# A change to a kernel

A Trainium2 kernel in raw Bass. Each change is traced through the code before it is run; then its result is given, and at the end why.

## The inputs

From the reference program:

~~~python
D_MODEL = 1024
BATCH = 1
SEQ = 256
DEPTH = 2
GRID_W = 64
CTX_LEN = 256
N_MOD = 6
NORM_EPS = 1e-6
NEG_INF = -1e30
ROPE_BASE = 10000.0
Q_BLOCK = 128
A_HEAD_DIM = 64
A_HEADS = D_MODEL // (2 * A_HEAD_DIM)
A_WIDTH = A_HEADS * A_HEAD_DIM
WIN_ROWS_MAX = 8
WIN_COLS = 16
B_WIDTH = D_MODEL // 2
B_CONV = 31
C_WIDTH = D_MODEL // 2
C_CONV = 3
D_QK_DIM = 64
D_V_DIM = 2 * D_QK_DIM
D_HEADS = D_MODEL // (4 * D_QK_DIM)
D_QK_COLS = D_HEADS * 2 * D_QK_DIM
D_WIDTH = D_HEADS * D_V_DIM
EVEN_IN = 3 * A_WIDTH + 2 * B_WIDTH
EVEN_OUT = A_WIDTH + B_WIDTH
ODD_IN = 3 * C_WIDTH + 2 * D_QK_COLS + D_WIDTH
ODD_OUT = C_WIDTH + D_WIDTH
N_GROUPS = 4
EXPERTS_PER_GROUP = 8
N_EXPERTS = N_GROUPS * EXPERTS_PER_GROUP
TOP_K = 2
D_EXPERT = D_MODEL // 4
N_EVEN = (DEPTH + 1) // 2
N_ODD = DEPTH // 2
kernel_name = "hybrid_natten_conformer_shortconv_diffattn_hmoe_dit"
_drawn_inputs = setup_inputs
def setup_inputs(seed: int = 0) -> dict:
    key = jax.random.key(seed)
    ks = iter(jax.random.split(key, 32))
    def nrm(shape, scale):
        return jax.random.normal(next(ks), shape, jnp.float32) * scale
    return {
        "x": nrm((BATCH, SEQ, D_MODEL), 1.0),
        "c": nrm((BATCH, D_MODEL), 1.0),
        "ctx": nrm((BATCH, CTX_LEN, D_MODEL), 1.0),
        "c_ctx": nrm((D_MODEL,), 1.0),
        "w_mod": nrm((DEPTH, D_MODEL, N_MOD * D_MODEL), D_MODEL ** -0.5),
        "b_mod": nrm((DEPTH, N_MOD * D_MODEL), 0.02),
        "norm_mix": 1.0 + nrm((DEPTH, D_MODEL), 0.05),
        "norm_ffn": 1.0 + nrm((DEPTH, D_MODEL), 0.05),
        "norm_final": 1.0 + nrm((D_MODEL,), 0.05),
        "even_w_in": nrm((N_EVEN, D_MODEL, EVEN_IN), D_MODEL ** -0.5),
        "even_w_out": nrm((N_EVEN, EVEN_OUT, D_MODEL), EVEN_OUT ** -0.5),
        "even_rpb": nrm((N_EVEN, A_HEADS, 2 * WIN_ROWS_MAX - 1, 2 * WIN_COLS - 1), 0.02),
        "even_dw": nrm((N_EVEN, B_CONV, B_WIDTH), B_CONV ** -0.5),
        "even_dw_b": nrm((N_EVEN, B_WIDTH), 0.01),
        "even_ln_g": 1.0 + nrm((N_EVEN, B_WIDTH), 0.05),
        "even_ln_b": nrm((N_EVEN, B_WIDTH), 0.01),
        "odd_w_in": nrm((N_ODD, D_MODEL, ODD_IN), D_MODEL ** -0.5),
        "odd_w_out": nrm((N_ODD, ODD_OUT, D_MODEL), ODD_OUT ** -0.5),
        "odd_conv": nrm((N_ODD, C_CONV, C_WIDTH), C_CONV ** -0.5),
        "odd_lambda": nrm((N_ODD, 4, D_QK_DIM), 0.1),
        "odd_subln": 1.0 + nrm((N_ODD, D_V_DIM), 0.05),
        "moe_wg": nrm((DEPTH, D_MODEL, N_GROUPS), D_MODEL ** -0.5),
        "moe_bg": nrm((DEPTH, N_GROUPS), 0.01),
        "moe_we": nrm((DEPTH, D_MODEL, N_EXPERTS), D_MODEL ** -0.5),
        "moe_be": nrm((DEPTH, N_EXPERTS), 0.01),
        "moe_w1": nrm((DEPTH, N_EXPERTS, D_MODEL, D_EXPERT), D_MODEL ** -0.5),
        "moe_w3": nrm((DEPTH, N_EXPERTS, D_MODEL, D_EXPERT), D_MODEL ** -0.5),
        "moe_w2": nrm((DEPTH, N_EXPERTS, D_EXPERT, D_MODEL), D_EXPERT ** -0.5),
    }
def setup_inputs(seed=0):
    import zlib
    import numpy as np
    out = dict(_drawn_inputs(seed))
    spreads = {}
    factors = {'even_rpb': 3.094, 'odd_subln': 2.754}
    for name, (base, spread) in spreads.items():
        noise = np.random.default_rng([zlib.crc32(name.encode()), seed]).standard_normal(out[name].shape)
        drawn = base * np.exp(spread * noise) if base else spread * noise
        out[name] = jnp.asarray(drawn.astype(out[name].dtype))
    for name, factor in factors.items():
        out[name] = (out[name] * factor).astype(out[name].dtype)
    return out
~~~

## The kernel

This version passes the check below. Parts that the changes do not touch are left out, as marked.

~~~python
from contextlib import ExitStack
import numpy as np
import concourse.bass as bass
from concourse import mybir
F32 = mybir.dt.float32
I32 = mybir.dt.int32
F16 = mybir.dt.float16
ALU = mybir.AluOpType
ACT = mybir.ActivationFunctionType
AX = mybir.AxisListType
P = 128
D = 1024
# ... lines 13 to 15 left out
NCH = D // P
GRID_W = 64
# ... lines 18 to 20 left out
A_HEADS = 8
# ... lines 22 to 25 left out
LAM_INIT = 0.8 - 0.6 * float(np.exp(-0.3))
GROUPS = 4
PER_GROUP = 8
EXPERTS = GROUPS * PER_GROUP
BLK = 256
RING = 12
SLOT = NCH * BLK
PER_LOOP = 4
CAP = 64
NBLK = TOK // CAP
SKIP = 2048
MOD_PER_LAYER = 6
BANKS = 8
C_ID, C_SWAP, C_TRI, C_ONE, C_REV, C_IOTA, C_VAL, C_POW, C_OFF = 0, 128, 256, 384, 512, 640, 704, 720, 752
# ... lines 40 to 42 left out
def constants():
# ... lines 44 to 63 left out
    place = np.stack([t // GRID_W, t % GRID_W]).astype(np.float32)
# ... lines 65 to 70 left out
UNITS = 2 * A_HEADS
# ... lines 72 to 77 left out
NORM_ORDER = [(1, 0, 3, 2), (3, 2, 1, 0), (1, 0, 3, 2), (1, 0), (1, 0)]
# ... lines 79 to 81 left out
def psum_plan():
    jobs = []
    def add(name, who, wide=1):
        jobs.append((name, who, wide))
# ... lines 86 to 121 left out
    for i, (what, b, _) in list(enumerate(EVEN_BLOCKS))[2:]:
# ... lines 123 to 129 left out
    for n in range(UNITS):
# ... lines 131 to 139 left out
        if n in COL_AFTER:
            add(("col",) + COL_AFTER[n], "dve")
    add(("OC", 3), "act")
    add(("mean",), "dve")
# ... lines 144 to 149 stand in the diff
    transposed(1, 3, 2)
    norm_and_logits(0, (3, 2))
# ... lines 152 to 159 stand in the diff
    def conv_halves(k):
# ... lines 161 to 196 left out
    plan, drained, last_of_bank, at = {}, {"act": 0, "dve": 0}, {}, 0
# ... lines 198 to 207 left out
def slots_before():
    at, n = {}, 0
    even = []
    for i in range(len(EVEN_BLOCKS)):
        even.append((("in0", i), 1))
# ... lines 213 to 235 stand in the diff
    plan = psum_plan()
    at = slots_before()
    ctx = ExitStack()
    with ctx:
        def sb(name, shape, dt=F32):
            return ctx.enter_context(nc.sbuf_tensor(name, shape, dt))
        def sem(name):
            return ctx.enter_context(nc.semaphore(name))
        X = sb("X", [P, 4, D])
        ring = sb("ring", [P, RING, SLOT])
        RH = sb("RH", [P, 4096])
# ... lines 247 to 254 stand in the diff
        craw = sb("craw", [P, 2, NCH])
# ... lines 256 to 266 stand in the diff
        ps = ctx.enter_context(nc.psum_tensor("ps", [P, BANKS, 512], F32))
        ident = const[:, C_ID:C_ID + P]
        swap = const[:, C_SWAP:C_SWAP + P]
        reverse = const[:, C_REV:C_REV + P]
        ones = const[:, C_ONE:C_ONE + P]
        iota = const[:, C_IOTA:C_IOTA + CAP]
# ... lines 273 to 285 left out
        GF = modrow[:, 0:4, :].rearrange("p v n -> p (v n)")
        chan_rows = RAB[:, 0:512]
        V = RAB[:, 0:2048].rearrange("p (t d) -> p t d", t=4)
        Y = RAB[:, 2048:4096].rearrange("p (c t) -> p c t", c=4)
        DP = RAB[:, 2048:4096].rearrange("p (n k) -> p n k", n=4)
        Z = RM[:, :].rearrange("p (c s t) -> p c s t", c=4, s=2)
        SQ = RM[:, 0:2048].rearrange("p (c t) -> p c t", c=4)
        SG = PR
# ... lines 294 to 305 stand in the diff
        XGX, YSX = RH[:, 3072:3584], RH[:, 3584:4096]
        XT = RT[:, 0:1024].rearrange("p (b j a s) -> p b j a s", b=2, j=4, a=2)
        XTX = RT[:, 1024:1536].rearrange("p (j a s) -> p j a s", j=4, a=2)
        SA = RT[0:CAP, 1536:2048].rearrange("p (b f) -> p b f", b=2)
        HID = RT[0:CAP, 2048:2560].rearrange("p (b f) -> p b f", b=2)
# ... lines 311 to 325 left out
        lam = small[:, 116:124]
        subln = small[:, 124:125]
        sublns = small[:, 125:126]
# ... lines 329 to 331 left out
        topw = small[:, 152:160].rearrange("p (t k) -> p t k", t=4)
# ... lines 333 to 336 left out
        def temp(at, *shape):
            n = int(np.prod(shape))
            names = "abcd"[:len(shape)]
            return RM[:, at:at + n].rearrange(f"p ({' '.join(names)}) -> p {' '.join(names)}",
                                              **{k: v for k, v in zip(names, shape)})
        logits = temp(0, 4, GROUPS + EXPERTS)
        chosen = RM[:, 144:208].bitcast(F16).rearrange("p (t e) -> p t e", t=4)
        first_choice, second_choice = temp(272, 4, EXPERTS), temp(400, 4, EXPERTS)
        masked, cand = temp(528, 4, EXPERTS), temp(656, 4, EXPERTS)
        choices, ranked = temp(272, 2, 4, EXPERTS), temp(528, 2, 4, EXPERTS)
        gcand, ghot = temp(912, 4, GROUPS), temp(928, 4, GROUPS)
        rarg = temp(960, 5, 4)
# ... lines 349 to 355 stand in the diff
        rows_of = PR[:, 1, 0:256].bitcast(F16).rearrange("p (n v e) -> p n v e", n=8, v=2)
        psum_full = sem("psum_full")
        act_drained = sem("act_drained")
# ... lines 359 to 365 stand in the diff
            sem(n) for n in ("ld_const", "ld_x", "ld_ctx", "ld_c", "ld_bmod", "ld_rows", "ld_grow",
                             "ld_lam", "ld_rot", "ld_final"))
# ... lines 368 to 374 left out
        x_normed = sem("x_normed")
# ... lines 376 to 381 left out
        ld_bias1 = {v: sem(f"ld_bias1_{v}") for v in range(MOD_PER_LAYER)}
        bias_ready = sem("bias_ready")
        max_ready = sem("max_ready")
# ... lines 385 to 390 left out
        h_stored = sem("h_stored")
        router_exp = sem("router_exp")
        router_max = sem("router_max")
# ... lines 394 to 400 stand in the diff
        xT_full, xT_ready = sem("xT_full"), sem("xT_ready")
# ... lines 402 to 414 left out
        lam_sums, lam_exp, lam_ready = sem("lam_sums"), sem("lam_exp"), sem("lam_ready")
# ... lines 416 to 428 left out
        h_before = [sum(norm_tiles[:k]) for k in range(6)]
        xu_mix = [8, 8 + 4 + 4]
        xu_moe = [8 + 4, 8 + 4 + 4 + 2]
        def hT_drained(eng, k):
            last = NORM_ORDER[k][-1]
            drained(eng, "hT", k, last, 0)
            drained(eng, "hT", k, last, 1)
# ... lines 436 to 439 left out
        def full(eng, *name):
            eng.wait_ge(psum_full, plan[name]["full"])
            return bank_of(name)
# ... lines 443 to 448 stand in the diff
            word = eng.value_load(extra_i[0:1, l, i:i + 1] if isinstance(i, int) else
                                  extra_i[0:1, l, bass.ds(i, 1)], min_val=0, max_val=4095)
            return [(word >> (3 * q)) & 7 for q in range(PER_LOOP)]
        def load_gate(eng, l, v):
            streams = (LATENT, CONTEXT)[:2 - l]
            eng.wait_ge(gate_stored[l, v], 16 * len(streams))
            for s in streams:
                eng.dma_start(G[:, s, :], gate_row[l, v][s:s + 1, :].broadcast_to([P, D])).then_inc(ld_gate[l, v], 16)
        def bias_row(eng, v):
            bias = A["b_mod"][1].rearrange("(v j n) -> v j n", j=4, n=BLK)
            for s in (LATENT, CONTEXT):
                eng.dma_start(modrow[s:P:32, v, :], bias[v]).then_inc(ld_bias1[v], 16)
                if v in (1, 4):
                    name = "norm_mix" if v == 1 else "norm_ffn"
                    eng.dma_start(grow[s:P:32, v // 4, :],
                                  A[name][1].rearrange("(j n) -> j n", n=BLK)).then_inc(ld_bias1[v], 16)
        def store_gate(eng, l, v):
            for s in (LATENT, CONTEXT)[:2 - l]:
                eng.dma_start(gate_row[l, v][s, :].rearrange("(j n) -> j n", n=BLK),
                              modrow[s:P:32, v, :]).then_inc(gate_stored[l, v], 16)
        def position_bias(eng, h):
            rpb = A["even_rpb"]
            rows, cols = rpb.shape[2:]
            for half, row in ((0, 5), (1, 4)):
                src = bass.AP(rpb.tensor, (h * rows + row) * cols + WIN_COLS - GRID_W,
                              [[1, GRID_W], [cols, 6], [1, GRID_W]])
                eng.dma_start(BIAS[64 * half:64 * half + 64, h % 4, :, :], src).then_inc(
                    ld_bias[h % 4], 16)
        def router_weights(eng, l):
            for a in (0, 1):
                half = slice(512 * a, 512 * (a + 1))
                eng.dma_start(WR[:, 4 * a:4 * a + 4, 0:GROUPS],
                              A["moe_wg"][l, half, :].rearrange("(c p) n -> p c n", p=P)).then_inc(ld_router[l], 16)
# ... lines 482 to 487 left out
        def chained(eng, semaphore):
            count = [0]
            def step(ins, wait=True):
                count[0] += 1
                ins.then_inc(semaphore, 1)
                if wait:
                    eng.wait_ge(semaphore, count[0])
# ... lines 495 to 498 left out
        def _(sp):
            sp.dma_start(const[:, :], A["consts"]).then_inc(ld_const, 16)
            slots_filled = [0]
            def load(halves):
                n = slots_filled[0]
                if n >= RING:
                    sp.wait_ge(ring_free, n - RING + 1)
                for dst, src in halves(ring[:, n % RING, :]):
                    sp.dma_start(dst, src).then_inc(landed[n % RING], 16)
# ... lines 508 to 526 left out
            def experts(l):
                base = at[f"moe{l}"]
                assert slots_filled[0] == base
                def weight(slot, landing, i, q, k):
                    e = i * PER_LOOP + q
                    one = slice(e, e + 1) if isinstance(e, int) else bass.ds(e, 1)
                    w = A[("moe_w1", "moe_w3", "moe_w2")[k]][l, one, :, :]
                    for a in (0, 1):
                        if k < 2:
                            src = w[:, 512 * a:512 * (a + 1), :].rearrange("e (p j) n -> p (e j n)", j=4)
                        else:
# ... lines 538 to 582 stand in the diff
            modulation(0, (1,))
            for i, (_, _, b) in enumerate(EVEN_BLOCKS):
                columns(A["even_w_in"][0], b, rows="tiles")
                if i == 0:
                    modulation(0, (0,))
                if i == 5:
                    drained(sp, "col", 0, 0)
                    bias_row(sp, 0)
                    bias_row(sp, 1)
# ... lines 592 to 594 left out
                    modulation(MOD_BEHIND[i][0], MOD_BEHIND[i][1:])
# ... lines 596 to 601 stand in the diff
            modulation(1, (0,))
            sp.wait_ge(max_ready, 2)
            for h in (4, 5):
                position_bias(sp, h)
            sp.wait_ge(gate_stored[0, 2], 32)
            bias_row(sp, 2)
            modulation(1, (1,))
            drained(sp, "col", 0, 3)
            bias_row(sp, 3)
            modulation(1, (3,))
            sp.wait_ge(max_ready, 6)
            for h in (6, 7):
                position_bias(sp, h)
            drained(sp, "col", 0, 4)
            bias_row(sp, 4)
            drained(sp, "mod", 0, 5)
# ... lines 618 to 630 stand in the diff
                    modulation(1, (5,))
# ... lines 632 to 641 left out
        def _(pe):
# ... lines 643 to 652 left out
            def free(k):
                free_due[0] += k
# ... lines 655 to 658 left out
            def slot(n):
                pe.wait_ge(landed[n % RING], 32 * (n // RING + 1))
# ... lines 661 to 679 left out
            def columns_of(l, v):
                bank = open_bank("col", l, v)
                if v in (1, 4):
                    pe.wait_ge(row_scale, 2 * l + (1 if v == 1 else 2))
                else:
                    drained(pe, "mod", l, v)
                pick = ident.rearrange("p (j k) -> p j k", j=4)[:, :, 0:2]
                for hf in (0, 1):
                    mm = pe.matmul(bank[:, 8 * hf:8 * hf + 8].rearrange("p (j s) -> p j s", j=4),
                                   modrow[:, v, P * hf:P * (hf + 1)], pick, start=True, stop=True)
                    freed(mm)
                close(mm)
# ... lines 692 to 769 left out
            def ranks(l):
                T = tiles_of[l]
                bank = open_bank("rank", l)
                pe.wait_ge(one_hot, l + 1)
                M, tri, every = chosen, zero_one[:, 0, :], zero_one[:, 1, :]
# ... lines 775 to 784 left out
            def slot_rows(l, part):
                T = tiles_of[l]
                n_blocks = T * P // CAP
# ... lines 788 to 801 left out
            def experts(l):
                n0, base = EXPERTS * l, at[f"moe{l}"]
# ... lines 804 to 806 left out
                def T(i, q, start=False):
                    n, b = i * PER_LOOP + (n0 + q), q % 2
                    pe.wait_ge(gathered[q % 4], (i + ((n0 + q) // 4 + 1)) * 16)
                    if not start:
                        pe.wait_ge(xT_ready, n - 1)
                    for j in range(4):
                        mm = pe.transpose(ps[:, b, P * j:P * (j + 1)], XG[:, q % 4, j:512:4], ident)
                        if j == 0:
# ... lines 815 to 826 stand in the diff
                def U(i, q, start=False):
# ... lines 828 to 862 left out
                def more(i, q, count):
                    w = [weight(i, q, k, wait=False) for k in (0, 1)]
                    bank = ps[:, 7, :]
                    with pe.If(count > 0):
                        with pe.Fori(0, count):
# ... lines 868 to 878 left out
                            for f in (0, 1):
                                mm = pe.transpose(bank[:, CAP * f:CAP * (f + 1)], HIDX[:, f:BLK:2],
                                                  ident[0:CAP, 0:CAP])
                            mm.then_inc(x_hidT_full, 1)
# ... lines 883 to 890 stand in the diff
                    Hd(i, q - 1)
                    U(i, q)
                    more(i, q, count)
                    used(i, q, (0, 1))
                    Dn(i, q - 1)
                    used(i, q - 1, (2,))
# ... lines 897 to 904 left out
                pe.wait_ge(extra_ready, l + 1)
                c = extra_counts(pe, l, 0)
                more(0, 0, c[0])
# ... lines 908 to 914 stand in the diff
                c = extra_counts(pe, l, LAST_GROUP)
                for q in range(PER_LOOP):
                    step(LAST_GROUP, q, c[q], ahead=(q < PER_LOOP - 1))
                Hd(LAST_GROUP, PER_LOOP - 1)
                Dn(LAST_GROUP, PER_LOOP - 1)
                used(LAST_GROUP, PER_LOOP - 1, (2,))
                pe.wait_ge(y_ready, n0 + EXPERTS)
# ... lines 922 to 1043 left out
                mm = pe.matmul(bank, ones, Y[:, ct, :], start=(ct == 0), stop=(ct == 3))
            close(mm)
# ... lines 1046 to 1051 stand in the diff
                mm = pe.matmul(bank, ones, SQ[:, ct, :], start=(ct == 0), stop=(ct == 3))
            close(mm)
# ... lines 1054 to 1116 left out
            def projected(what, b):
                w = slot(in1[what, b])
                tok = SEQ if what == "dq" else TOK
                for ft in (0, 1):
                    bank = open_bank(what, b, ft)
                    first = b == 0 and ft == 0
# ... lines 1123 to 1132 left out
            def conv_halves(n):
                for what, b, ft in CONV_WITH[n]:
                    w = slot(in1[what, b])
                    bank = open_bank(what, b, ft)
# ... lines 1137 to 1144 stand in the diff
            stream_T(CONTEXT)
# ... lines 1146 to 1200 left out
        def _(act):
# ... lines 1202 to 1220 left out
            def norm_tile(k, i):
                T = norm_tiles[k]
# ... lines 1223 to 1231 left out
            def squares_of(l, t, h):
                T, part = tiles_of[l], sumsq_parts[:, l, t, :]
                place = NORM_ORDER[1 + 2 * l].index(t)
# ... lines 1235 to 1489 left out
            for b in (0, 1):
                for f in (0, 1):
                    bank = full(act, "dv", b, f)
                    drain(V[:, 2 * f:2 * f + 2, BLK * b:BLK * (b + 1)], bank.rearrange("p (t n) -> p t n", t=2))
# ... lines 1494 to 1511 left out
            for g in (0, 1):
                drain(dT[:, 2 * g:2 * g + 2, :], full(act, "DT", g).rearrange("p (h q) -> p h q", h=2), ACT.Identity, scale=sublns)
            for h in (0, 1):
                squares_of(1, 1, h)
# ... lines 1516 to 1522 stand in the diff
            for i, t in enumerate(TILE_ORDER[2]):
                act.wait_ge(final_ready, i + 1)
                act.dma_start(A["out"][0, P * t:P * (t + 1), :], H[:, t, :]).then_inc(stored, 16)
        @block.vector
        def _(dve):
# ... lines 1528 to 1533 left out
            step(dve.tensor_copy(zero_one[:, 0, :], const[:, C_TRI:C_TRI + P]), wait=False)
            step(dve.tensor_copy(zero_one[:, 1, :], ones))
            def modulation(l, v):
# ... lines 1537 to 1542 left out
                if v in (1, 4):
                    drained(dve, "mod", l, v)
                    dve.scalar_tensor_tensor(out=modrow[:, v, :], in0=modrow[:, v, :], scalar=1.0,
                                             in1=grow[:, v // 4, :], op0=ALU.add, op1=ALU.mult).then_inc(row_scale, 1)
            def normed_tile(k, t):
                dve.wait_ge(norm_root, h_before[k] + NORM_ORDER[k].index(t) + 1)
                step(dve.reciprocal(rstd[:, k, t:t + 1], root[:, k, t:t + 1]))
                dve.tensor_scalar(H[:, t, :], X[:, t, :], rstd[:, k, t:t + 1], None, ALU.mult).then_inc(x_normed, 1)
            def final_tile(t):
                dve.wait_ge(norm_root, h_before[4] + NORM_ORDER[4].index(t) + 1)
                step(dve.reciprocal(rstd[:, 4, t:t + 1], root[:, 4, t:t + 1]))
                dve.wait_ge(ld_final, 16)
# ... lines 1555 to 1599 left out
            def first_of(best, hot, ts):
                n = ts.stop - ts.start
                c, every = cand[:, ts, :], [P, n, EXPERTS]
# ... lines 1603 to 1630 left out
            def route(l):
                T = tiles_of[l]
# ... lines 1633 to 1636 left out
                dve.tensor_tensor(rarg[:, 4, 0:T], emax2[:, 0:T], emax[:, 0:T], ALU.subtract).then_inc(router_max, 1)
                for k in (0, 1):
                    step(dve.tensor_tensor(rows_of[:, k * T:(k + 1) * T, :, :],
                                           choices[:, k, 0:T, :].unsqueeze(2).broadcast_to([P, T, 2, EXPERTS]),
                                           const[:, C_VAL + 8 * k:C_VAL + 8 * k + 2 * T].rearrange("p (t v) -> p t v", v=2)
                                           .unsqueeze(3).broadcast_to([P, T, 2, EXPERTS]), ALU.mult), wait=False)
                bank = full(dve, "rank", l)
                step(dve.tensor_tensor(ranked[:, :, 0:T, :], choices[:, :, 0:T, :],
                                       bank[:, 0:EXPERTS * T].rearrange("p (t e) -> p t e", t=T).unsqueeze(1)
                                       .broadcast_to([P, 2, T, EXPERTS]), ALU.mult), wait=False)
# ... lines 1647 to 1649 left out
                n_blocks = T * P // CAP
# ... lines 1651 to 1660 left out
                done(dve.tensor_scalar(idx[:, 0, :, :].rearrange("p v e -> p (v e)"), bank[:, 0:2 * EXPERTS],
                                       const[:, C_OFF:C_OFF + 1], None, ALU.add))
                for b in range(2, n_blocks):
# ... lines 1664 to 1688 stand in the diff
                n0 = EXPERTS * l
                def hidden(i, q):
                    n, b = i * PER_LOOP + (n0 + q), q % 2
                    dve.wait_ge(gate_ready, n + 1)
                    dve.tensor_tensor(HID[:, b, :], SA[:, b, :], ps[CAP:P, 2 + b, 0:BLK], ALU.mult).then_inc(hid_ready, 1)
# ... lines 1694 to 1698 left out
                def more(q, count):
                    bank = ps[:, 7, :]
                    with dve.If(count > 0):
                        with dve.Fori(0, count):
# ... lines 1703 to 1705 left out
                            dve.tensor_tensor(HIDX, SAX, bank[CAP:P, 0:BLK], ALU.mult).then_inc(x_hid_ready, 1)
# ... lines 1707 to 1713 left out
                dve.wait_ge(extra_ready, l + 1)
# ... lines 1715 to 1745 left out
            def columns_of(l, v):
                done(dve.tensor_copy(cols[:, 2 * l + v // 3, v % 3, :, :, :].rearrange("p h j s -> p (h j s)"),
                                     full(dve, "col", l, v)[:, 0:16]))
# ... lines 1749 to 1791 left out
            def maxima(n):
                ft, qt = n // 4, n % 4
                bank = full(dve, "S", n)
                if n >= 1:
                    dve.wait_ge(max_ready, n)
# ... lines 1797 to 1802 left out
                dve.tensor_scalar(nmax[:, 2 * n:2 * n + 2], small[:, 96:98], -1.0, None, ALU.mult).then_inc(max_ready, 1)
            def normalise(n):
# ... lines 1805 to 1809 left out
                step(dve.tensor_scalar(probs[:, 0, :], probs[:, 0, :], rsum[:, 0:1], None, ALU.mult), wait=False)
# ... lines 1811 to 1814 left out
            for n in range(UNITS):
# ... lines 1816 to 1821 left out
                if n in COL_AFTER:
                    columns_of(*COL_AFTER[n])
            bank = full(dve, "mean")
            for ct in range(4):
                ins = dve.scalar_tensor_tensor(out=Y[:, ct, :], in0=bank, scalar=-1.0 / 512, in1=Y[:, ct, :],
# ... lines 1827 to 1835 stand in the diff
                dve.tensor_tensor(Y[:, ct, :], Y[:, ct, :], SD, ALU.mult).then_inc(ln_scaled, 1)
            dve.wait_ge(ln_scaled, 4)
# ... lines 1838 to 1849 stand in the diff
                gated_half(0, 1, h)
            modulated(0, 3)
            modulated(0, 2)
            normed_tile(1, 1)
# ... lines 1854 to 1861 stand in the diff
            stream_T(LATENT)
# ... lines 1863 to 1870 left out
            dve.wait_ge(ld_rot, 16)
            stream_T(CONTEXT)
            def diff_maxima(n):
                banks = [full(dve, "DS", n, m) for m in (0, 1)]
                for m in (0, 1):
                    step(dve.tensor_reduce((m1, m2)[m], banks[m], AX.X, ALU.max), wait=False)
                step.sync()
                dve.tensor_scalar(nmax[:, 2 * n:2 * n + 2], small[:, 96:98], -1.0, None, ALU.mult).then_inc(max_ready, 1)
                dve.wait_ge(max_ready, UNITS + n + 1)
            def diff_normalise(n):
                drained(dve, "DS", n, 1)
                if n >= 1:
                    dve.wait_ge(probs_ready, UNITS + n)
                k, first, second = 2 * (n % 4), DP[:, 2 * (n % 2), :], DP[:, 2 * (n % 2) + 1, :]
                step(dve.reciprocal(rsum[:, 0:2], sums[:, k:k + 2]))
                step(dve.tensor_tensor(rsum[:, 2:3], rsum[:, 1:2], lam[:, 5:6], ALU.mult), wait=False)
# ... lines 1887 to 1953 left out
        def _(pool):
# ... lines 1955 to 1975 left out
            def experts(l):
# ... lines 1977 to 1983 left out
                def gather(i, q):
                    n = i * PER_LOOP + (n0 + q)
                    pool.wait_ge(xT_full, n - 3)
                    e = i * PER_LOOP + q
                    col = idx[:, 0, 0, e:e + 1] if isinstance(e, int) else idx[:, 0, 0, bass.ds(e, 1)]
                    pool.tensor_copy(GIDX[q % 4], col).then_inc(gidx_ready, 1)
                    pool.wait_ge(gidx_ready, n + 1 - PER_LOOP * (l + 1))
                    pool.sem_inc(pool_passed, 1)
                    pool.indirect_dma_start(out=XG[:, q % 4, :], out_offset=None, in_=hrow[l],
                                            in_offset=bass.IndirectOffsetOnAxis(ap=GIDX[q % 4], axis=0),
                                            bounds_check=2 * tokens[l] - 1, oob_is_err=False).then_inc(gathered[q % 4], 16)
                def scatter(i, q):
# ... lines 1996 to 1998 left out
                    col = idx[:, 0, 1, e:e + 1] if isinstance(e, int) else idx[:, 0, 1, bass.ds(e, 1)]
# ... lines 2000 to 2035 left out
                def ahead(i, q, count):
                    with pool.If(count > 0):
                        fetch(i * PER_LOOP + q, 0)
                def more(i, q, count):
                    with pool.If(count > 0):
                        with pool.If(count > 1):
                            with pool.Fori(0, count - 1) as k:
                                finish()
# ... lines 2044 to 2056 stand in the diff
                    first_gather(q)
                pool.wait_ge(extra_ready, l + 1)
                counts = extra_counts(pool, l, 0)
                ahead(0, 0, counts[0])
# ... lines 2061 to 2070 left out
                for b in (0, 1):
                    pool.wait_ge(scattered[b], 16 * (n0 + EXPERTS) // 2)
# ... lines 2073 to 2089 left out
def kernel(**inputs):
# ... lines 2091 to 2093 left out
    consts, rotary = constants()
# ... lines 2095 to 2103 left out
~~~

## The check

Each version is built for the chip and then run in the instruction-level simulator with its race detector on. The run must end, and the outputs must be finite and agree with the reference within bounds. A version can fail by a data race, a semaphore race, a deadlock, NaN or inf, wrong values, a read of memory that it has not written, or a refusal by the build. The simulator fills memory that was never written with NaN and refuses most reads of bytes that still belong to an earlier tile.

## Change 1, to the kernel above

~~~diff
--- before.py
+++ after.py
@@ -144,6 +144,8 @@
     add(("mod", 1, 2), "dve")
     add(("col", 1, 1), "dve")
     add(("col", 1, 0), "dve")
+    add(("col", 1, 4), "dve")
+    add(("col", 1, 3), "dve")
     add(("var",), "act")
     for t in (3, 2, 1):
         mixed(0, t)
@@ -152,8 +154,6 @@
     add(("rank", 0), "dve")
     add(("slots", 0, 0), "dve")
     add(("slots", 0, 1), "dve")
-    add(("col", 1, 4), "dve")
-    add(("col", 1, 3), "dve")
     def stream(s):
         for i in range(4):
             add(("xT", s, i), "act" if i % 2 else "dve")
@@ -213,23 +213,26 @@
         if i in MOD_BEHIND:
             even.append((("mod",) + MOD_BEHIND[i], 4))
     for name, slots in (("mod01", 4), even[0], ("mod00", 4), *even[1:], ("mod", 4 * len(MOD_ORDER)), ("mod12", 4),
-                        ("out0", 4), ("moe0", MOE_SLOTS), ("in1", 6), ("mod15", 4), ("conv1", 6), ("out1", 4),
-                        ("moe1", MOE_SLOTS)):
+                        ("out0", 4), ("moe0", MOE_SLOTS[0]), ("in1", 6), ("mod15", 4), ("conv1", 6), ("out1", 4),
+                        ("moe1", MOE_SLOTS[1])):
         at[name] = n
         n += slots
     return at
-SPARE = {(3, 0): 0, (3, 1): 1, (2, 2): 2}
-HELD = [(1, 2), (3, 0), (3, 1)]
-MOE_SLOTS = 3 * EXPERTS - len(SPARE)
-FIRST = {(0, 0): 0, (0, 1): 1, (1, 0): 2, (1, 1): 3, (0, 2): 4, (2, 0): 5, (2, 1): 6, (1, 2): 7, (3, 2): 10}
+SPARE = {0: {(1, 2): 3, (2, 2): 0, (4, 2): 4, (5, 2): 1, (7, 2): 2, (8, 2): 5},
+         1: {(1, 2): 6, (3, 2): 4, (4, 2): 0, (6, 2): 1, (7, 2): 3, (9, 2): 2, (11, 0): 5}}
+MOE_SLOTS = [3 * EXPERTS - len(SPARE[l]) for l in (0, 1)]
 LAST_GROUP = EXPERTS // PER_LOOP - 1
-def ring_place(base, i, q, k):
-    if isinstance(i, int) and i == 0 and (q, k) in FIRST:
-        return base + FIRST[q, k]
-    if k < 2:
-        return base + 3 * q - 4 + k
-    final = isinstance(i, int) and (i, q) == (LAST_GROUP, PER_LOOP - 1)
-    return base + 3 * q + 1 - (2 if final else 0)
+PEELED = 3
+def order_of_use():
+    for e in range(EXPERTS):
+        yield from ((e, 0), (e, 1))
+        if e:
+            yield e - 1, 2
+    yield EXPERTS - 1, 2
+IN_RING = {l: [w for w in order_of_use() if w not in SPARE[l]] for l in (0, 1)}
+def ring_place(l, i, q, k):
+    g = i if isinstance(i, int) else PEELED
+    return IN_RING[l].index((PER_LOOP * g + q, k)) - RING * g
 ODD_BLOCKS = [("dq", 0, 6), ("dq", 1, 7), ("dk", 0, 8), ("dk", 1, 9), ("dv", 0, 10), ("dv", 1, 11),
               ("cc", 0, 2), ("cu", 0, 4), ("cb", 0, 0), ("cc", 1, 3), ("cu", 1, 5), ("cb", 1, 1)]
 def trunk(nc, A):
@@ -247,8 +250,8 @@
         RT = sb("RT", [P, 4096])
         RAB = sb("RAB", [P, 4096])
         G = sb("G", [P, 2, D])
-        modrow = sb("modrow", [P, MOD_PER_LAYER, BLK])
-        grow = sb("grow", [P, 2, BLK])
+        mod_rows = sb("mod_rows", [P, MOD_PER_LAYER + 2, BLK])
+        modrow, grow = mod_rows[:, 0:MOD_PER_LAYER, :], mod_rows[:, MOD_PER_LAYER:, :]
         const = sb("const", [P, C_END])
         csilu = sb("csilu", [P, NCH, 32])
         zero_one = sb("zero_one", [P, 2, P], F16)
@@ -256,11 +259,11 @@
         WR = sb("WR", [P, NCH, 64])
         RB = sb("RB", [P, GROUPS + EXPERTS])
         RM = sb("RM", [P, 2288])
-        BIAS = sb("BIAS", [P, 4, 6, 64])
+        BIASF = sb("BIAS", [P, SLOT])
         PR = sb("PR", [P, 2, 512])
         chan = sb("chan", [P, 4, 40])
         cols = sb("cols", [P, 4, 2, 2, 4, 2])
-        small = sb("small", [P, 256])
+        small = sb("small", [P, 216])
         idx = sb("idx", [P, NBLK, 2, EXPERTS], I32)
         sidx = sb("sidx_all", [P, 24], I32)
         extra_i = sb("extra_i", [1, 2, EXPERTS // PER_LOOP], I32)
@@ -294,12 +297,14 @@
         SD = PR[:, 0, :]
         CU = RM[:, 0:4 * (SEQ + 2)].rearrange("p (c t) -> p c t", c=4)
         CC = RM[:, 1032:1032 + 1024].rearrange("p (c t) -> p c t", c=4)
-        BIASF = BIAS[:, :, :, :].rearrange("p h j k -> p (h j k)")
-        LAMROW, LAM_JUNK = BIASF[:, 512:768], BIASF[:, 768:896].rearrange("p (i n) -> p i n", i=2)
+        BIAS = BIASF[:, 0:1536].rearrange("p (h j k) -> p h j k", h=4, j=6)
+        LAMROW, LAM_JUNK = BIASF[:, 1536:1792], BIASF[:, 1792:1920].rearrange("p (i n) -> p i n", i=2)
         COS, SIN = BIASF[:, 0:SEQ], BIASF[:, SEQ:2 * SEQ]
         CV = BIASF[:, 512:1536].rearrange("p (c t) -> p c t", c=4)
         OD = PR[:, :, :].rearrange("p a b -> p (a b)").rearrange("p (n d) -> p n d", n=8)
-        spare = [RAB[:, 0:2048], RAB[:, 2048:4096], G[:, :, :].rearrange("p s d -> p (s d)")]
+        spare = [RAB[:, 0:2048], RAB[:, 2048:4096], G[:, :, :].rearrange("p s d -> p (s d)"), BIASF[:, :],
+                 mod_rows[:, :, :].rearrange("p v n -> p (v n)"), RM[:, 0:SLOT],
+                 X[:, 2:4, :].rearrange("p t d -> p (t d)")]
         back = [RT[:, 0:2048], RT[:, 2048:4096], RAB[:, 0:2048], RAB[:, 2048:4096]]
         XG = RH[:, 0:2048].rearrange("p (b d) -> p b d", b=4)
         YS = RH[:, 2048:3072].rearrange("p (b d) -> p b d", b=2)
@@ -349,7 +354,7 @@
         rexp = temp(980, 5, 4)
         gmax, emax, emax2, least, gsum = [temp(1000 + 4 * i, 4) for i in range(5)]
         rank_of = temp(1020, 8)
-        count, blocks, packed = temp(1032, EXPERTS), temp(1064, EXPERTS), temp(1096, EXPERTS)
+        count = temp(1032, EXPERTS)
         words = temp(1128, EXPERTS // PER_LOOP)
         at_slot = RM[:, 1136:1648].bitcast(F16).rearrange("p (b n s) -> p b n s", b=2, n=8)
         LT = RM[:, 1648:2160].rearrange("p (t n) -> p t n", t=4)
@@ -359,7 +364,7 @@
         dve_drained = sem("dve_drained")
         landed = [sem(f"landed{i}") for i in range(RING)]
         ring_free = sem("ring_free")
-        spare_landed = [sem(f"spare_landed{k}") for k in range(3)]
+        spare_landed = [sem(f"spare_landed{k}") for k in range(len(spare))]
         gate_stored = {(l, v): sem(f"gate_stored{l}{v}") for l in (0, 1) for v in (2, 5)}
         ld_gate = {(l, v): sem(f"ld_gate{l}{v}") for l in (0, 1) for v in (2, 5)}
         ld_const, ld_x, ld_ctx, ld_c, ld_bmod, ld_rows, ld_grow, ld_lam, ld_rot, ld_final = (
@@ -394,7 +399,7 @@
         one_hot = sem("one_hot")
         slot_hot = sem("slot_hot")
         slot_used = sem("slot_used")
-        extra_ready = sem("extra_ready")
+        extra_ready, routed = sem("extra_ready"), sem("routed")
         gidx_ready, sidx_ready = sem("gidx_ready"), sem("sidx_ready")
         gathered = [sem(f"gathered{i}") for i in range(4)]
         scattered = [sem(f"scattered{i}") for i in range(2)]
@@ -443,6 +448,8 @@
         def drained(eng, *name):
             job = plan[name]
             eng.wait_ge(act_drained if job["who"] == "act" else dve_drained, job["drained"])
+        def spare_filled(l, n):
+            return 32 * sum(n in SPARE[m].values() for m in range(l + 1))
         def job_after(i, q, k):
             return (i, q + k) if q + k < PER_LOOP else (i + 1, q + k - PER_LOOP)
         def extra_counts(eng, l, i):
@@ -538,45 +545,73 @@
                             src = w.rearrange("e (p f) n -> p f (e n)", p=P)[:, a, :]
                         sp.dma_start(slot[:, 1024 * a:1024 * (a + 1)], src).then_inc(landing, 16)
                 def in_ring(i, q, k):
-                    s = ring_place(base, i, q, k)
+                    s = base + ring_place(l, i, q, k)
                     sp.wait_ge(ring_free, i * RING + (s - RING + 1))
                     weight(ring[:, s % RING, :], landed[s % RING], i, q, k)
-                def in_spare(k):
-                    q = 2 if k == 2 else 3
-                    weight(spare[k], spare_landed[k], 0, q, k)
-                for q, k in ((0, 0), (0, 1), (1, 0), (1, 1)):
-                    in_ring(0, q, k)
+                def next_in_ring(n):
+                    for _ in range(n):
+                        e, k = next(ahead)
+                        in_ring(e // PER_LOOP, e % PER_LOOP, k)
+                def in_spare(n):
+                    (e, k), = [w for w, place in SPARE[l].items() if place == n]
+                    weight(spare[n], spare_landed[n], e // PER_LOOP, e % PER_LOOP, k)
+                ahead = iter(IN_RING[l])
                 if l == 0:
+                    next_in_ring(4)
+                    sp.wait_ge(lam_sums, 1)
+                    in_spare(3)
                     drained(sp, "OC", 3)
                     in_spare(0)
-                for q, k in ((0, 2), (2, 0), (2, 1), (1, 2)):
-                    in_ring(0, q, k)
-                if l == 0:
+                    next_in_ring(4)
+                    drained(sp, "col", 1, 3)
+                    sp.wait_ge(gate_stored[1, 2], 16)
+                    in_spare(4)
+                    next_in_ring(2)
                     full(sp, "out", 0, 0, 1)
+                    in_spare(1)
+                    drained(sp, "out", 0, 0, 1)
+                    in_spare(2)
                 else:
+                    next_in_ring(2)
+                    sp.wait_ge(x_normed, h_before[3])
+                    in_spare(6)
+                    next_in_ring(4)
+                    sp.wait_ge(gate_stored[1, 5], 16)
+                    in_spare(4)
+                    next_in_ring(2)
                     full(sp, "DO", 2 * D_HEADS - 1)
                     in_spare(0)
-                in_spare(1)
-                drained(sp, "out", l, 0, 1)
-                in_spare(2)
-                in_ring(1, 0, 0)
-                sp.wait_ge(gathered[1], 16 * (EXPERTS // PER_LOOP * l + 1))
-                in_ring(1, 0, 1)
-                in_ring(0, 3, 2)
-                in_ring(1, 1, 0)
-                in_ring(1, 1, 1)
-                in_ring(1, 0, 2)
-                for q in (2, 3):
-                    in_ring(1, q, 0)
-                    in_ring(1, q, 1)
-                    in_ring(1, q - 1, 2)
-                with sp.Fori(2, LAST_GROUP + 1) as i:
+                    in_spare(1)
+                    full(sp, "DT", 1)
+                    in_spare(3)
+                    next_in_ring(2)
+                    drained(sp, "out", 1, 0, 1)
+                    in_spare(2)
+                    next_in_ring(1)
+                if l == 0:
+                    sp.wait_ge(gathered[1], 16)
+                    next_in_ring(2)
+                else:
+                    sp.wait_ge(h_stored, 16 * 6)
+                    next_in_ring(1)
+                    sp.wait_ge(gathered[1], 16 * (EXPERTS // PER_LOOP + 1))
+                sp.wait_ge(routed, l + 1)
+                in_spare(5)
+                for e, k in ahead:
+                    if e < PER_LOOP * PEELED and (e, k) != (PER_LOOP * PEELED - 1, 2):
+                        in_ring(e // PER_LOOP, e % PER_LOOP, k)
+                with sp.Fori(PEELED, LAST_GROUP + 1) as i:
                     for q in range(PER_LOOP):
                         in_ring(i, q, 0)
                         in_ring(i, q, 1)
                         in_ring(i, q - 1, 2)
                 in_ring(LAST_GROUP, PER_LOOP - 1, 2)
-                slots_filled[0] += MOE_SLOTS
+                slots_filled[0] += MOE_SLOTS[l]
+                if l == 0:
+                    bias_row(sp, 5)
+                    sp.dma_start(BIASF[:, 0:512], A["rotary"]).then_inc(ld_rot, 16)
+                else:
+                    sp.dma_start(GF, A["norm_final"].rearrange("(o d) -> o d", o=1).broadcast_to([P, D])).then_inc(ld_final, 16)
                 load_gate(sp, l, 5)
             sp.dma_start(X[:, 0:2, :], A["x"][0].rearrange("(t p) d -> p t d", p=P)).then_inc(ld_x, 16)
             sp.dma_start(X[:, 2:4, :], A["ctx"][0].rearrange("(t p) d -> p t d", p=P)).then_inc(ld_ctx, 16)
@@ -596,6 +631,7 @@
             modulation(0, (4,))
             router_weights(sp, 0)
             sp.dma_start(subln, A["odd_subln"].rearrange("o p -> p o")).then_inc(ld_lam, 16)
+            sp.dma_start(LAMROW, A["odd_lambda"].rearrange("o a b -> o (a b)").broadcast_to([P, 256])).then_inc(ld_lam, 16)
             drained(sp, "mod", 0, 2)
             store_gate(sp, 0, 2)
             modulation(0, (5,))
@@ -618,13 +654,8 @@
             store_gate(sp, 0, 5)
             modulation(1, (4,))
             modulation(1, (2,))
-            sp.wait_ge(gate_stored[0, 5], 32)
-            bias_row(sp, 5)
             for b in range(4):
                 columns(A["even_w_out"][0], b, rows="tiles")
-            sp.wait_ge(max_ready, UNITS)
-            sp.dma_start(LAMROW, A["odd_lambda"].rearrange("o a b -> o (a b)").broadcast_to([P, 256])).then_inc(ld_lam, 16)
-            sp.dma_start(BIASF[:, 0:512], A["rotary"]).then_inc(ld_rot, 16)
             experts(0)
             for i, (_, _, b) in enumerate(ODD_BLOCKS):
                 if i == 6:
@@ -815,12 +846,12 @@
                             freed(mm)
                     mm.then_inc(xT_full, 1)
                 def weight(i, q, k, wait=True):
-                    if isinstance(i, int) and i == 0 and (q, k) in SPARE:
-                        n = SPARE[q, k]
+                    if isinstance(i, int) and (PER_LOOP * i + q, k) in SPARE[l]:
+                        n = SPARE[l][PER_LOOP * i + q, k]
                         if wait:
-                            pe.wait_ge(spare_landed[n], 32 * (l + 1))
+                            pe.wait_ge(spare_landed[n], spare_filled(l, n))
                         return spare[n]
-                    s = ring_place(base, i, q, k)
+                    s = base + ring_place(l, i, q, k)
                     if wait:
                         pe.wait_ge(landed[s % RING], (i + (s // RING + 1)) * 32)
                     return ring[:, s % RING, :]
@@ -883,8 +914,7 @@
                             pe.wait_ge(x_hidT_ready, x)
                             down(weight(i, q, 2), lambda f: HTX[:, f, :], bank).then_inc(x_y_full, 1)
                 def used(i, q, ks):
-                    first = isinstance(i, int) and i == 0
-                    free(sum(not (first and (q, k) in HELD) for k in ks))
+                    free(sum(not isinstance(i, int) or (PER_LOOP * i + q, k) not in SPARE[l] for k in ks))
                 def step(i, q, count, ahead=True):
                     if ahead:
                         T(*job_after(i, q, 1))
@@ -908,7 +938,11 @@
                 used(0, 0, (0, 1))
                 for q in range(1, PER_LOOP):
                     step(0, q, c[q])
-                with pe.Fori(1, LAST_GROUP) as i:
+                for i in range(1, PEELED):
+                    c = extra_counts(pe, l, i)
+                    for q in range(PER_LOOP):
+                        step(i, q, c[q])
+                with pe.Fori(PEELED, LAST_GROUP) as i:
                     c = extra_counts(pe, l, i)
                     for q in range(PER_LOOP):
                         step(i, q, c[q])
@@ -1046,6 +1080,8 @@
             modulation(1, 2, at["mod12"])
             columns_of(1, 1)
             columns_of(1, 0)
+            columns_of(1, 4)
+            columns_of(1, 3)
             bank = open_bank("var")
             for ct in range(4):
                 pe.wait_ge(squared, ct + 1)
@@ -1137,8 +1173,6 @@
                     close(by_feature(bank[:, 0:SEQ], w, ft, hT[:, :, 0:SEQ]))
                     if ft == 1:
                         free(1)
-            columns_of(1, 4)
-            columns_of(1, 3)
             stream_T(LATENT)
             for b in (0, 1):
                 projected("dq", b)
@@ -1516,7 +1550,6 @@
             norm_and_logits(1, ())
             router_exps(1)
             table(ACT.Silu)
-            act.dma_start(GF, A["norm_final"].rearrange("(o d) -> o d", o=1).broadcast_to([P, D])).then_inc(ld_final, 16)
             experts(1)
             outputs_back(1)
             combine_pair(1, 0)
@@ -1664,25 +1697,27 @@
                     if b >= 3:
                         dve.wait_ge(slot_used, (0, NBLK - 2)[l] + b - 2)
                     hot(b)
-                dve.wait_ge(router_exp, l + 1)
-                step(dve.tensor_reduce(gsum[:, 0:T], rexp[:, 0:T, :], AX.X, ALU.add))
-                step(dve.scalar_tensor_tensor(out=gsum[:, 0:T], in0=rexp[:, 4, 0:T], scalar=1.0, in1=gsum[:, 0:T],
-                                              op0=ALU.add, op1=ALU.mult))
-                step(dve.reciprocal(topw[:, 0:T, 0], gsum[:, 0:T]))
-                step(dve.tensor_tensor(topw[:, 0:T, 1], rexp[:, 4, 0:T], topw[:, 0:T, 0], ALU.mult))
+                over = temp(528, EXPERTS, n_blocks - 1)[0:1, :, :]
+                every = [1, EXPERTS, n_blocks - 1]
                 drained(dve, "rank", l)
-                step(dve.tensor_scalar(blocks[0:1, :], count[0:1, :], float(CAP), None, ALU.is_gt))
-                for b in range(2, n_blocks):
-                    step(dve.scalar_tensor_tensor(out=blocks[0:1, :], in0=count[0:1, :], scalar=float(CAP * b),
-                                                  in1=blocks[0:1, :], op0=ALU.is_gt, op1=ALU.add))
-                step(dve.tensor_tensor(packed[0:1, :], blocks[0:1, :], const[0:1, C_POW:C_POW + EXPERTS], ALU.mult))
-                step(dve.tensor_reduce(words[0:1, :], packed[0:1, :].rearrange("p (w e) -> p w e", e=PER_LOOP), AX.X, ALU.add))
+                step(dve.scalar_tensor_tensor(out=over, in0=count[0:1, :].unsqueeze(2).broadcast_to(every), scalar=1.0 / CAP,
+                                              in1=iota[0:1, 1:n_blocks].unsqueeze(1).broadcast_to(every),
+                                              op0=ALU.mult, op1=ALU.is_gt))
+                step(dve.tensor_tensor(over, over, const[0:1, C_POW:C_POW + EXPERTS].unsqueeze(2).broadcast_to(every), ALU.mult))
+                step(dve.tensor_reduce(words[0:1, :], over.rearrange("p (w q) b -> p w (q b)", q=PER_LOOP), AX.X, ALU.add))
                 bank = full(dve, "slots", l, 1)
                 done(dve.tensor_scalar(idx[:, 1:n_blocks, :, :].rearrange("p b v e -> p (b v e)"),
                                        bank[:, 0:2 * EXPERTS * (n_blocks - 1)],
                                        const[:, C_OFF:C_OFF + 1], None, ALU.add))
                 drained(dve, "slots", l, 1)
                 dve.tensor_copy(extra_i[0:1, l, :], words[0:1, :]).then_inc(extra_ready, 1)
+                dve.wait_ge(router_exp, l + 1)
+                step(dve.tensor_reduce(gsum[:, 0:T], rexp[:, 0:T, :], AX.X, ALU.add))
+                step(dve.scalar_tensor_tensor(out=gsum[:, 0:T], in0=rexp[:, 4, 0:T], scalar=1.0, in1=gsum[:, 0:T],
+                                              op0=ALU.add, op1=ALU.mult))
+                step(dve.reciprocal(topw[:, 0:T, 0], gsum[:, 0:T]))
+                dve.wait_ge(extra_ready, l + 1)
+                dve.tensor_tensor(topw[:, 0:T, 1], rexp[:, 4, 0:T], topw[:, 0:T, 0], ALU.mult).then_inc(routed, 1)
             extras = dve.alloc_register("dve_extras")
             dve.reg_mov(extras, 0)
             def experts(l):
@@ -1827,9 +1862,17 @@
                                                op0=ALU.mult, op1=ALU.add)
                 ins.then_inc(centred, 1)
             done(dve.tensor_copy(m1, bank[:, 0:1]))
+            dve.wait_ge(ld_lam, 32)
+            for i in (0, 1):
+                step(dve.tensor_tensor_reduce(LAM_JUNK[:, i, :], LAMROW[:, 128 * i:128 * i + 64],
+                                              LAMROW[:, 128 * i + 64:128 * i + 128], 1.0, 0.0, ALU.mult, ALU.add,
+                                              lam[:, i:i + 1]), wait=False)
+            dve.tensor_scalar(sublns, subln, 1.0 - LAM_INIT, None, ALU.mult).then_inc(lam_sums, 1)
             modulation(1, 2)
             columns_of(1, 1)
             columns_of(1, 0)
+            columns_of(1, 4)
+            columns_of(1, 3)
             drained(dve, "var")
             step(dve.reciprocal(SD, SD))
             for ct in range(4):
@@ -1838,12 +1881,6 @@
             for t in (3, 2):
                 for h in (0, 1):
                     gated_half(0, t, h)
-            dve.wait_ge(ld_lam, 32)
-            for i in (0, 1):
-                step(dve.tensor_tensor_reduce(LAM_JUNK[:, i, :], LAMROW[:, 128 * i:128 * i + 64],
-                                              LAMROW[:, 128 * i + 64:128 * i + 128], 1.0, 0.0, ALU.mult, ALU.add,
-                                              lam[:, i:i + 1]), wait=False)
-            dve.tensor_scalar(sublns, subln, 1.0 - LAM_INIT, None, ALU.mult).then_inc(lam_sums, 1)
             for t in (3, 2):
                 normed_tile(1, t)
             for h in (0, 1):
@@ -1854,8 +1891,6 @@
             norm_and_logits(0, (3, 2))
             route(0)
             experts(0)
-            columns_of(1, 4)
-            columns_of(1, 3)
             combine_pair(0, 0)
             for t in (1, 0):
                 normed_tile(2, t)
@@ -2044,13 +2079,13 @@
                                 fetch(i * PER_LOOP + q, k + 1)
                         finish()
                 def one(i, q, counts, last=False, first=False):
-                    if not last:
-                        gather(i + 1, q)
                     more(i, q, counts[q])
                     if q + 1 < PER_LOOP:
                         ahead(i, q + 1, counts[q + 1])
                     elif not last:
                         ahead(i + 1, 0, extra_counts(pool, l, i + 1)[0])
+                    if not last:
+                        gather(i + 1, q)
                     if not first:
                         scatter(i, q - 1)
                 for q in range(PER_LOOP):
~~~

### Trace

1. The diff in order:
- `psum_plan`, PE and DVE: `col 1,4` and `col 1,3` move before `var`.
- `SPARE` becomes per layer (6 and 7 places), `MOE_SLOTS` 90 and 89, `ring_place` from a list, `PEELED = 3`.
- `modrow` and `grow` join in `mod_rows`. `BIASF` grows to 2048 floats, `small` falls to 216, and `LAMROW` moves to 1536.
- Spares 3 to 6 are `BIASF`, `mod_rows`, `RM[0:2048]` and `X[2:4]`.
- New semaphore `routed`, and 7 `spare_landed`.
- SP `experts`: new load order and waits. `bias_row(sp, 5)`, the rotary load and the `GF` load follow the expert weights, and `LAMROW` loads early.
- SP loses `sp.wait_ge(gate_stored[0, 5], 32)` and `max_ready, UNITS`.
- PE `weight`/`used` and its peeled groups follow the new tables.
- DVE `route`: `over` replaces `blocks`/`packed`, and `topw` comes last. Lambda sums move before `modulation(1, 2)`.
- Pool `one`: `gather(i + 1, q)` comes after `more` and `ahead`.

2. PSUM order. The plan is `mod 1,2`, `col 1,1`, `col 1,0`, `col 1,4`, `col 1,3`, `var`. PE opens them in that order, and DVE calls `columns_of` in that order after `modulation(1, 2)`. For v=4, PE waits `row_scale` 4, and SP loads `modulation(1, (4,))` before `modulation(1, (2,))`. The three lists agree.

3. Ring arithmetic. Layer 0 holds 96 - 6 = 90 entries.
- First trips: (0,0), (0,1), (1,0), (1,1), then (0,2), (2,0), (2,1), (3,0), then (3,1), (4,0), then (4,1), (3,2): 12 slots. The last waits `ring_free >= base`, so only earlier jobs' frees are needed.
- Peeled trips end before (11,2). The Fori begins with (12,0), (12,1), (11,2), which is the order of use, and q=-1 gives index (11,2).
- Middle trip i=5: each group beyond the peeled ones has 12 entries, so index(12+q) - 36 + 60 is right.
- Last: (31,2) has index 89, s = base+89-84, and the wait is 84+s-11 = base+78. PE computes the same s and waits `(i + (s // RING + 1)) * 32`.

Layer 1 has 89 entries, and its latest spare is (11,0), still peeled. Its counts 2+4+2+2+1+1 also make 12. `used` omits exactly the `SPARE[l]` keys, including (3,2) reached as i=1, q-1=-1. Closed.

4. `spare_filled`: spare 6 is absent in layer 0, so layer 1 waits 32. Spares 0 to 5 wait 32 then 64. Each fill is two DMAs of 16. Closed.

5. Does spare 3 overwrite lambda data or the attention bias? `in_spare(3)` waits `lam_sums` 1, which sits on the DVE instruction after both `tensor_tensor_reduce` calls, and DVE is strict FIFO. The attention maxima precede it on DVE. `LAMROW` at 1536:1792 is outside `BIAS` 0:1536, and DVE waits `ld_lam` 32, the sum of the subln and lambda loads. The rotary load follows the final ring wait base+78, which needs PE frees issued after expert 1 used the place. Closed by that wait.

6. Spare 4 in layer 0 is all of `mod_rows`: 6 modulation rows plus 2 grow rows. Its guards are `drained(sp, "col", 1, 3)` and `sp.wait_ge(gate_stored[1, 2], 16)`. Accessors by row:
- v=0, 1, 3, 4: PE reads them in `columns_of`, finished with col 1,3, which is last.
- v=2: the layer 1 gate store, one stream, 16. Its issuing line is left out.
- v=5: still the layer 0 gate. `store_gate(sp, 0, 5)` issues two DMAs that read `modrow[s:P:32, 5, :]` and add 16 each to `gate_stored[0, 5]`.

What orders the v=5 read before the spare write? The removed `sp.wait_ge(gate_stored[0, 5], 32)` did so ahead of `bias_row(sp, 5)`. After the change the next printed SP wait on that semaphore is inside `load_gate(sp, l, 5)`, at the end of `experts(0)`, after `in_spare(4)`.

7. Can another edge cover it? `gate_stored[1, 2]` is a different semaphore counting a different DMA. The `ring_free` and `landed` counts come from PE frees and weight loads; none is an increment of the store. Both DMAs being on the SP queue does not settle it: the Trainium skill (DMA: Bandwidth & Descriptors) states that nothing orders DMAs across the 16 engines and that the completion semaphore is the ordering. The store walks source rows of stride 32, four of them; the spare load walks 128 partitions. They divide over engines differently, so the per-ring read order does not carry over. The same kernel waits `gate_stored[0, 2]` 32 before `bias_row(sp, 2)`. The spare's halves are `slot[:, 1024 * a:1024 * (a + 1)]`; row 5 occupies floats 1280:1536, inside the second half on all partitions. The overlap is real: a DMA read and a DMA write with no printed order between them. Whether a left-out engine waits `gate_stored[0, 5]` before its layer 1 gate store cannot be seen.

8. Layer 1 use of spare 4: `gate_stored[1, 5]` 16 covers the v=5 gate there, and v=2's store long precedes it. `GF` over the same rows loads after the ring waits. Closed.

9. Spare 5, `RM[0:2048]`: the `routed` increment follows `router_exp`, the full `slots l,1` bank (PE has read `at_slot`), and the `extra_ready` wait. Its own instruction is the last read of `rexp`. Closed.

10. Spare 6, `X[2:4]`: `x_normed` 12 is 4+4+4, after the last context normalisation reads X. Later combines name latent tiles only. Closed.

11. `over` in layer 0 is 32*7 = 224 floats at 528:752, short of `count` at 1032. count/64 > b equals count > 64b exactly. With q weights the sum over (q b) gives the same packed word, provided iota holds 1 to 7, which a left-out line sets. It is legal for DVE: all SBUF at partition 0.

12. Pool reorder: `gather(i+1, q)` waits `xT_full` for job (i, q). PE's `more(i, q)` follows T(i, q+1), whose gather was issued one group earlier; for q=3, T(i+1, 0) uses the gather issued in `one(i, 0)`. No cycle. The SP wait `gathered[1]` 16 relies on `first_gather`, which needs no new weight. Closed.

13. Space: `BIASF` adds 2048 B per partition and `small` gives back 160 B. The total cannot be formed, and the top index used in `small` is left out.

14. Weighing: the ring order, the counts and the Pool order hold. The one fault found is the layer 0 fill of `mod_rows` while `store_gate(sp, 0, 5)` may still be reading row 5, with its only wait removed. It is an absence of order on every schedule, unless a hidden engine supplies the edge. The forecast is a data race reported at `in_spare(4)` in layer 0.

Verdict before the run: it fails with a data race (chance of passing: 30 in 100).

### Result

The version passed the check. It also gave the right result on a Trainium2 chip.

## Why change 1 passed

A near version deadlocked:

~~~text
DeadlockException: Deadlock detected!
simulate(): machine quiescent with 7 timeline(s) still parked — deadlock:
  Core 0: PE waits for SP, SP waits for PE.
  The program has branches, so an instruction said to be still to come may never run.
  Core 0: PE is stuck at I-2785 (EventSemaphore, just before kernel.py:869): landed7 (Sem110) is 160 and must be >= 224. SP I-305 (DMACopy, kernel.py:547) would add 16, but SP is stuck at it; 15 more instructions would add to it.
[cut]
~~~

From that version to this one:

~~~diff
--- before.py
+++ after.py
@@ -232,7 +232,6 @@
 IN_RING = {l: [w for w in order_of_use() if w not in SPARE[l]] for l in (0, 1)}
 def ring_place(l, i, q, k):
-    if isinstance(i, int):
-        return IN_RING[l].index((PER_LOOP * i + q, k))
-    return IN_RING[l].index((PER_LOOP * PEELED + q, k)) - RING * PEELED
+    g = i if isinstance(i, int) else PEELED
+    return IN_RING[l].index((PER_LOOP * g + q, k)) - RING * g
 ODD_BLOCKS = [("dq", 0, 6), ("dq", 1, 7), ("dk", 0, 8), ("dk", 1, 9), ("dv", 0, 10), ("dv", 1, 11),
               ("cc", 0, 2), ("cu", 0, 4), ("cb", 0, 0), ("cc", 1, 3), ("cu", 1, 5), ("cb", 1, 1)]
~~~

The rule comes from the code. Callers already count one ring turn per group, so `ring_place` must return a place relative to the group. SP waits `ring_free` at `i * RING + (s - RING + 1)`, and PE waits `landed` at `(i + (s // RING + 1)) * 32`. With `g = i if isinstance(i, int) else PEELED`, the line `- RING * g` cancels that turn.

For layer 0, (4,0) has index 9, so s = base - 3 and SP waits for base - 2, the same as absolute place base + 9. The last weight, (31,2), waits for base + 78.

The near version returned the absolute index for every integer i and subtracted `RING * PEELED` only in the loop form. Group 0 was unchanged. In a peeled group i >= 1, SP asked for 12·i extra frees and PE for i extra fills (32·i). PE could not free more before weights landed, and SP would not load before the frees. The message shows this: `landed7` is 160, five fills, while PE needs 224, seven, and SP is stuck at the DMACopy that would add 16. The message does not name the group, but the code does. To load (4,0), the first weight of group 1, SP asked for base + 10 frees, and PE can free at most nine of the ring weights of group 0, base + 9, before that weight lands. So the two-fill gap is one fill truly due plus one in excess at i = 1. `LAST_GROUP` is also an integer and was also shifted.

The trace in hindsight. Step 7 went wrong. It dismissed `sp.wait_ge(gate_stored[1, 2], 16)` because it counts another DMA, and compared the engine split of the row 5 store with that of the spare load. The useful comparison is of the row 5 store with later DMAs on the same queue.

Both gate stores come from `modrow[s:P:32, v, :]` into four rows, so by the Trainium skill (DMA: Bandwidth & Descriptors) HWDGE puts each on the lowest four engines. Within one engine's queue, a later completion guarantees that earlier descriptors have finished reading, and the full 16 needs all four engines. If a later DMA follows on the same queue and uses these four engines too, a wait for its full semaphore value covers the row 5 read. The result shows no race reported, and one chip run was right; neither proves this edge.

Step 14 also overstated "an absence of order on every schedule". Step 3's arithmetic recounts correctly, and it closed the risk that the near version's run exposes.

To carry over. When a place function serves both unrolled and looped groups, check that it subtracts exactly the turns its callers add, in both forms. Before calling a removed DMA wait a race, check whether a retained wait on a later DMA with the same queue and engine split implies that the earlier reads finished.
